# Trunk layer pair: convolution, attention and gated recurrence with seven-product matmuls

A Trainium2 kernel in Tile, and a series of changes to it. Each change is traced through the code, then its result is given.

The first layer builds `mix` rows from convolution and attention, and `w_out` adds their projection into `xa`; `to_h1` then stores `xa` to `xd` and splits its scaled values into high and low parts in `h1`. Two projections (`oi`, `og`) are formed for four `SETS` by a seven-product block scheme: `x_sums` and `x_diff` form combinations of the four quarters of the activations, `items` form those of the weights, and `x_diff` borrows the right halves of `h1[0]` to `h1[7]` for `S3` until `restore` writes them back. Weights pass through the single-buffer slots of `wsp`; `begin(n)` forms items up to `n + 2` and loads items up to `n + 3`, and raw blocks go through the five tags of `ring`. Matrix instructions keep the order of the code, other engines are scheduled by their dependencies, and Python generators in `chains` advance one step per `tick`, so the code order of a read and its write depends on the count of ticks.

## The inputs

The reference program's inputs, by name, type and shape:

~~~text
x: float32 [1, 512, 2048]
ev_norm_g: float32 [1, 2048]
ev_w_in: float32 [1, 2048, 5184]
conv_w: float32 [1, 31, 1024]
conv_b: float32 [1, 1024]
conv_ln_g: float32 [1, 1024]
conv_ln_b: float32 [1, 1024]
mla_q_norm_g: float32 [1, 512]
mla_w_uq: float32 [1, 512, 8, 192]
mla_kv_norm_g: float32 [1, 512]
mla_w_ukv: float32 [1, 512, 8, 256]
ev_w_out: float32 [1, 2048, 2048]
od_norm_g: float32 [1, 2048]
od_w_in: float32 [1, 2048, 8192]
hgrn_lb_logits: float32 [2, 2048]
hgrn_norm_g: float32 [1, 128]
od_w_out: float32 [1, 2048, 2048]
final_norm_g: float32 [2048]
~~~

## The kernel

This version passes the check below. Parts that the changes do not touch are left out, as marked.

~~~python
from contextlib import ExitStack
import concourse.bass as bass
import concourse.tile as tile
from concourse import mybir
from concourse._compat import with_exitstack
F32 = mybir.dt.float32
F32R = mybir.dt.float32r
BF16 = mybir.dt.bfloat16
U8 = mybir.dt.uint8
AF = mybir.ActivationFunctionType
ALU = mybir.AluOpType
AX = mybir.AxisListType
P = 128
S = 512
D = 2048
NK = 16
EPS = 1e-6
CONV_K = 31
QSCALE = 192 ** -0.5
NEG = -1e30
WARM = 11
AHEAD = 2
RATE = 0.67
RATE0 = 0.4
MAN = "PE"
N_WTILES = 224
N_EARLY = 128
LAST = 2 * N_WTILES - NK
SETS = [("oi", 0), ("oi", 1), ("og", 0), ("og", 1)]
V_EVG, V_ODG, V_FING = 0, 16, 32
V_CW = 48
V_CB = V_CW + 8 * CONV_K
V_LNG = V_CB + 8
V_LNB = V_LNG + 8
V_QG = V_LNB + 8
V_KVG = V_QG + 4
V_L0 = V_KVG + 4
V_L1 = V_L0 + 16
V_HG = V_L1 + 16
NV = V_HG + 1
STORES = [0, 4, 8, 12, 14, 16]
@with_exitstack
def trunk(ctx: ExitStack, tc: tile.TileContext, x, w, ws, vec, cst, rope, msk, out, order):
    nc = tc.nc
    dve, act, pool, pe = nc.vector, nc.scalar, nc.gpsimd, nc.tensor
    ctx.enter_context(tc.manual_schedule(engines={getattr(mybir.EngineType, e) for e in MAN.split()}))
    cp = ctx.enter_context(tc.tile_pool(name="cp", bufs=1))
    hp = ctx.enter_context(tc.tile_pool(name="hp", bufs=1))
    wsp = ctx.enter_context(tc.tile_pool(name="wsp", bufs=1))
    sm = ctx.enter_context(tc.tile_pool(name="sm", bufs=4))
    tp = ctx.enter_context(tc.tile_pool(name="tp", bufs=2))
    ectx = ctx.enter_context(ExitStack())
    tpc = [ectx.enter_context(tc.tile_pool(name="tpc", bufs=2)), "c"]
    psm = ctx.enter_context(tc.tile_pool(name="psm", bufs=5, space=bass.MemoryType.PSUM))
    psx = ctx.enter_context(tc.tile_pool(name="psx", bufs=3, space=bass.MemoryType.PSUM))
    def ps_mm():
        return psm.tile([P, S], F32, name="mm", tag="mm")
    def ps_x():
        return psx.tile([P, S], F32, name="aux", tag="aux")
    def tmp(name="t", bufs=None):
        if name == "c":
            return tpc[0].tile([P, S], F32, name=name, tag=tpc[1])
        return tp.tile([P, S], F32, name=name, tag=name, bufs=bufs)
    chains = []
    def spawn(gen):
        chains.append(gen)
        return gen
    hooks = []
    def tick():
        for f in hooks:
            f()
        for g in list(chains):
            if next(g, chains) is chains:
                chains.remove(g)
    def finish(*gens):
        while any(g in chains for g in gens):
            for g in [g for g in chains if g in gens]:
                if next(g, chains) is chains:
                    chains.remove(g)
    nhalf = cp.tile([P, 4], F32, name="nhalf")
    pool.memset(nhalf, -0.5)
    warm = cp.tile([P, 4], F32, name="warm")
    act.activation(warm, nhalf, AF.Tanh)
    wz = cp.tile([P, S], BF16, name="wz", tag="rb")
# ... lines 85 to 88 left out
    vs = cp.tile([P, NV], F32, name="vs")
# ... lines 90 to 92 left out
    def slot(n, dt, name):
        return wsp.tile([P, 2 * S], dt, name=name, tag=f"s{n}")
    def prefetch(parts=1):
        raw = slot(count[1] % 3, F32, "raw")
        n = 2 * S // parts
        for i in range(parts):
            nc.sync.dma_start(raw[:, i * n:(i + 1) * n], w[count[1]][:, i * n:(i + 1) * n])
            if i + 1 < parts:
                yield
        count[1] += 1
        raws.append(raw)
    ready = []
    def prepare():
        n = len(ready)
        if n % 2 == 0 and count[1] == n // 2:
            for _ in prefetch():
                pass
        src = raws[n // 2][:, (n % 2) * S:(n % 2 + 1) * S]
        t = slot(3 + n % 4, F32R, "wq")
        t = (t[:, :S], t[:, S:])
        split_plain(src, *t)
        ready.append(t)
    HI, LO = [2, 0, 1, 6], [3, 4, 5]
    turn = [0, 0]
    items = []
    done = [0, 0]
    pos = [0]
    def hi_slot(dt=F32R):
        turn[0] += 1
        return slot(HI[(turn[0] - 1) % 4], dt, "wh")
    def lo_slot():
        turn[1] += 1
        return slot(LO[(turn[1] - 1) % 3], F32R, "wl")
    class Loaded:
        def __init__(self, src):
            self.src = src
        def first(self):
            self.hi = hi_slot()
            pool.dma_start(self.hi, self.src)
        def second(self):
            self.lo = lo_slot()
            act.activation(self.lo, self.hi.bitcast(F32), AF.Copy, scale=-1.0)
            pool.dma_start(self.lo, self.src, accum_op=ALU.add)
        def part(self, j):
            sl = slice(j * S, (j + 1) * S)
            return self.hi[:, sl], self.lo[:, sl]
    class Kept(Loaded):
        def __init__(self, src, k):
            self.src, self.k = src, k
        def first(self):
            self.raw = hi_slot(F32)
            nc.sync.dma_start(self.raw, self.src)
        def second(self):
            self.t = [htile(self.k + j) for j in range(2)]
            for j in range(2):
                split_plain(self.raw[:, j * S:(j + 1) * S], *self.t[j])
        def part(self, j):
            return self.t[j]
    def step_first(n):
        while done[0] < min(n + 1, len(items)):
            items[done[0]].first()
            done[0] += 1
    def step_second(n):
        while done[1] < min(n + 1, len(items)):
            items[done[1]].second()
            done[1] += 1
    def begin(n):
        step_second(n + 2)
        step_first(n + 3)
        return items[n]
    def next_quarter(key):
        order.append(key)
        n = count[0]
        count[0] = n + 1
        if n < 2 * N_EARLY:
            while len(ready) <= min(n + (AHEAD if n >= 16 else 0), 2 * N_EARLY - 1):
                prepare()
            return ready[n]
        if n % 2 == 0:
            begin(pos[0])
            pos[0] += 1
        return items[pos[0] - 1].part(n % 2)
    def mm3(ps, a, b, asl, bsl, first, last):
        pe.matmul(ps, a[0][:, asl], b[0][:, bsl], start=first, stop=False)
        pe.matmul(ps, a[0][:, asl], b[1][:, bsl], start=False, stop=False)
        pe.matmul(ps, a[1][:, asl], b[0][:, bsl], start=False, stop=last)
    FULL = slice(0, S)
    def blocks(j):
        return slice(j * P, (j + 1) * P)
    def quarter(ps, wq, h, q, nk, sl=FULL):
        for j in range(4):
            k = 4 * q + j
            mm3(ps, wq, h[k], blocks(j), sl, k == 0, k == nk - 1)
    def dense(name, col, h, nk=NK):
        ps = ps_mm()
        for q in range(nk // 4):
            quarter(ps, next_quarter((name, col, q)), h, q, nk)
            tick()
        return ps
    def split_scaled(src, g, hi, lo):
        act.activation(hi, src, AF.Copy, scale=g)
        dve.scalar_tensor_tensor(out=lo, in0=src, scalar=g, in1=hi.bitcast(F32), op0=ALU.mult, op1=ALU.subtract)
    def split_plain(src, hi, lo):
        act.activation(hi, src, AF.Copy)
        dve.tensor_tensor(out=lo, in0=src, in1=hi.bitcast(F32), op=ALU.subtract)
    def add_square(src, acc, k, eng):
        if k == 0:
            act.activation(acc, src, AF.Square)
        else:
            t = tmp("c")[:, :acc.shape[-1]]
            act.activation(t, src, AF.Square)
            eng.tensor_tensor(out=acc, in0=acc, in1=t, op=ALU.add)
    def rstd_chain(acc, n, r, dst, delay=0, scale=None):
        accs = acc if isinstance(acc, tuple) else (acc,)
        nb = accs[0].shape[-1] // P
        for _ in range(delay):
            yield
        ps = ps_x()
        for b in range(nb):
            for i, a in enumerate(accs):
                pe.matmul(ps[:, b:b + 1], a[:, blocks(b)], ones[:, 0:1], start=i == 0, stop=i == len(accs) - 1)
        m = sm.tile([P, 4], F32, name="rm", tag="rm")
        dve.tensor_scalar(m[:, :nb], ps[:, 0:nb], 1.0 / n, EPS, op0=ALU.mult, op1=ALU.add)
        pool.tensor_tensor(out=r[:, :nb], in0=m[:, :nb], in1=nhalf[:, :nb], op=ALU.pow)
        if scale is not None:
            dve.tensor_scalar(r, r, scale, None, op0=ALU.mult)
        yield
        ps = ps_x()
        dg = tmp("c")
        for b in range(nb):
            dve.tensor_scalar(dg[:, blocks(b)], ident, r[:, b:b + 1], None, op0=ALU.mult)
        yield
        for b in range(nb):
            pe.matmul(ps[:, blocks(b)], ones, dg[:, blocks(b)], start=True, stop=True)
        if dst is not None:
            act.activation(dst, ps[:, :nb * P], AF.Copy)
        return ps
    def htile(k):
        return (hp.tile([P, S], F32R, name=f"hh{k}", tag=f"hh{k}"),
                hp.tile([P, S], F32R, name=f"hl{k}", tag=f"hl{k}"))
    def silu2(src, rb, dst):
        z = tmp("z")
        dve.tensor_tensor(out=z, in0=src, in1=rb, op=ALU.mult)
        t = tmp("th", bufs=1)
        act.activation(t, z, AF.Tanh, scale=0.5)
        dve.scalar_tensor_tensor(out=dst, in0=t, scalar=1.0, in1=z, op0=ALU.add, op1=ALU.mult)
        return dst
    acc = cp.tile([P, S], F32, name="acc", tag="acc")
    rb = cp.tile([P, S], F32, name="rb", tag="rb")
    r0 = cp.tile([P, 4], F32, name="r0", tag="r0")
    hT = []
    pcq = [ps_mm() for _ in range(4)]
    with tc.tile_pool(name="x0", bufs=1) as x0:
        xs = []
        def load_x(k, n):
            t = x0.tile([P, n * S], F32, name=f"x{k}")
            nc.sync.dma_start(t, x[:, k:k + n, :].rearrange("p a b -> p (a b)"))
            xs.extend(t[:, j * S:(j + 1) * S] for j in range(n))
        def h0(k):
            h = htile(k)
            split_scaled(xs[k], vs[:, V_EVG + k:V_EVG + k + 1], *h)
            hT.append(h)
        load_x(0, 1)
        pf = prefetch(2)
# ... lines 257 to 265 left out
        cs = cp.tile([P, 256], F32, name="cs")
        nc.sync.dma_start(cs, cst)
        mk = cp.tile([P, 512], U8, name="mk")
# ... lines 269 to 274 left out
        for q in range(4):
            for j in range(4):
# ... lines 277 to 279 left out
                if j == 0:
                    for i in range(1, 4):
                        h0(4 * q + i)
                quarter(pcq[j], wq, hT, q, NK)
                if j == 1:
                    for k in range(4 * q, 4 * q + 4):
                        add_square(xs[k], acc, k, pool)
                    if q == 3:
                        rc0 = spawn(rstd_chain(acc, D, r0, rb, delay=1))
                tick()
        finish(rc0)
    la = cp.tile([P, 16], F32, name="la")
# ... lines 292 to 294 left out
    nla = cp.tile([P, 16], F32, name="nla")
    dve.tensor_scalar(nla, la, -1.0, None, op0=ALU.mult)
    hgn = cp.tile([P, 1], F32, name="hgn")
    dve.tensor_scalar(hgn, vs[:, V_HG:V_HG + 1], -0.5, None, op0=ALU.mult)
    mix = {}
    em = ectx.enter_context(tc.tile_pool(name="em", bufs=1, reuse_waits="tile"))
    cwh = em.tile([P, 8 * CONV_K], F32, name="cwh")
    pool.tensor_scalar(cwh, vs[:, V_CW:V_CW + 8 * CONV_K], 0.5, None, op0=ALU.mult)
    identb = em.tile([P, P], BF16, name="identb")
    act.activation(identb, ident, AF.Copy)
    maskb = em.tile([P, P], BF16, name="maskb")
# ... lines 306 to 308 left out
    dr = ctx.enter_context(tc.tile_pool(name="dr", bufs=1, space=bass.MemoryType.DRAM))
    mctx = ExitStack()
    mp = mctx.enter_context(tc.tile_pool(name="mp", bufs=1, reuse_waits="tile"))
    cr = mp.tile([P, S], F32, name="cr")
    sr = mp.tile([P, S], F32, name="sr")
    rk = mp.tile([P, S], F32, name="rk", tag="qnh")
# ... lines 315 to 317 left out
    def lowrank(name, gcol, a, ps, k):
        c = tmp("z")
        dve.tensor_tensor(out=c, in0=ps, in1=rb, op=ALU.mult)
        h = (mp.tile([P, S], F32R, name=f"{name}h{k}"), mp.tile([P, S], F32R, name=f"{name}l{k}"))
        split_scaled(c, vs[:, gcol + k:gcol + k + 1], *h)
        add_square(c, a, k, dve)
        return h
    aq = tmp("m", bufs=1)
    cq = [lowrank("cq", V_QG, aq, pcq[k], k) for k in range(4)]
    rq = cp.tile([P, 4], F32, name="rq")
    rqb = mp.tile([P, S], F32, name="rqb")
    cqc = spawn(rstd_chain(aq, 512, rq, rqb, 3, QSCALE))
    akv = mp.tile([P, S], F32, name="akv", tag="kTh")
    ckv = [lowrank("ckv", V_KVG, akv, dense("ckv", k, hT), k) for k in range(4)]
    rkv = cp.tile([P, 4], F32, name="rkv")
    rkvb = mp.tile([P, S], F32, name="rkvb")
# ... lines 334 to 342 left out
    kpe = mp.tile([P, S], F32R, name="kpe")
# ... lines 344 to 348 left out
    def attention(h, vr, qpe, kT, qn, gate):
        j = h % 4
        prob = [None] * 4
        def scores(i):
# ... lines 353 to 359 left out
            nm = sm.tile([P, 1], F32, name="nm", tag="nm")
            dve.tensor_reduce(nm, ps[:, :n], axis=AX.X, op=ALU.max, negate=True)
            pr = mp.tile([P, n], F32, name=f"pr{i}", tag=f"pr{i}")
            sn = sm.tile([P, 1], F32, name="sn", tag="sn")
            act.activation(pr, ps[:, :n], AF.Exp, bias=nm, accum_out=sn)
            rs = sm.tile([P, 1], F32, name="rs", tag="rs")
# ... lines 366 to 369 left out
        def transposes(jb):
            pt = ps_x()
            n = (4 - jb) * P
            for i in range(jb, 4):
                pe.transpose(pt[:, blocks(i - jb)], prob[i][:, blocks(jb)], ident)
            pts[jb] = mp.tile([P, n], F32, name=f"pt{jb}", tag=f"pt{jb}")
            act.activation(pts[jb], pt[:, :n], AF.Copy)
        def av(po, jb):
            pe.matmul(po[:, jb * P:], vr[:, jb, blocks(j)], pts[jb], start=jb == 0, stop=jb == 3)
# ... lines 379 to 406 left out
    def stage():
        staged[0] += 1
        i = staged[0] % 2
        return em.tile([P, S], F32, name=f"m{i}", tag=f"m{i}")
    def spill(r, t):
        mix[r] = dr.tile([P, S], F32, name=f"mix{r}")
        nc.sync.dma_start(mix[r], t)
    def conv(c, u):
        while tapping[0] != c:
            yield
        y = cbuf[c > 3 and c % 2 == 0].tile([P, S], F32, name="y", tag="y")
# ... lines 418 to 433 left out
        st = sm.tile([P, 4, 6], F32, name="st", tag="st")
        mv = sm.tile([P, 4, 2], F32, name="mv", tag="mv")
# ... lines 436 to 438 left out
        rs = sm.tile([P, 4], F32, name="rs4", tag="rs4")
        dve.tensor_scalar(rs, mv[:, :, 1], EPS, None, op0=ALU.add)
        pool.tensor_tensor(out=rs, in0=rs, in1=nhalf, op=ALU.pow)
        nb = sm.tile([P, 4], F32, name="nb", tag="nb")
# ... lines 443 to 459 left out
        act.activation(t, yy, AF.Tanh, scale=0.5)
        while c not in gates:
            yield
        a = tmp("c")
        dve.scalar_tensor_tensor(out=a, in0=t, scalar=1.0, in1=yy, op0=ALU.add, op1=ALU.mult)
        m = stage() if c < 4 else cm[0].tile([P, S], F32, name=f"m{c}", tag=f"m{c}")
        dve.scalar_tensor_tensor(out=m, in0=a, scalar=0.25, in1=gates.pop(c), op0=ALU.mult, op1=ALU.mult)
        if c < 4:
            spill(c, m)
        else:
            mix[c] = m
    def start_conv(c, pv, pg):
        v = tmp("c")
        dve.tensor_tensor(out=v, in0=pv, in1=rb, op=ALU.mult)
        z = tmp("z")
        dve.tensor_tensor(out=z, in0=pg, in1=rb, op=ALU.mult)
        t = tmp("th", bufs=1)
        act.activation(t, z, AF.Tanh, scale=0.5)
        u = cbuf[c > 3 and c % 2 == 0].tile([P, S + CONV_K - 1], F32, name="u", tag="u")
        dve.memset(u[:, :CONV_K - 1], 0.0)
        dve.scalar_tensor_tensor(out=u[:, CONV_K - 1:], in0=t, scalar=1.0, in1=v, op0=ALU.add, op1=ALU.mult)
        return spawn(conv(c, u))
    cvs = []
    def conv_in(c):
        pv = dense("av", c, hT)
        cvs.append(start_conv(c, pv, dense("ag", c, hT)))
    def conv_gate(c):
        g = tp.tile([P, S], F32, name="gate", tag="gate", bufs=2)
        gates[c] = silu2(dense("az", c, hT), rb, g)
    def split_tile(name, src):
        t = (mp.tile([P, S], F32R, name=name + "h", tag=name + "h"), mp.tile([P, S], F32R, name=name + "l", tag=name + "l"))
        split_plain(src, *t)
        return t
    att = None
    for g in range(2):
        p1 = dense("qx1", g, cq, nk=4)
        p2 = dense("qx2", g, cq, nk=4)
        t1, t2, t3, t4 = [mp.tile([P, S], F32, name=f"t{i}", tag=f"t{i}") for i in range(4)]
# ... lines 498 to 501 left out
        pbz = dense("bz", 4 * g, hT)
        if att is not None:
            finish(att)
        wv = [next_quarter(("v", g, k)) for k in range(4)]
        vr = mp.tile([P, 4, S], F32, name="vr", tag="vr")
# ... lines 507 to 511 left out
        for j in range(4):
            h = 4 * g + j
            gate = silu2(pbz if j == 0 else dense("bz", h, hT), rb, tp.tile([P, S], F32, name="gate", tag="gate", bufs=2))
# ... lines 515 to 534 left out
    pv = dense("av", 4, hT)
    finish(att)
    mctx.close()
    xctx = ExitStack()
    xa = []
    def open_xa(stack):
        xp = stack.enter_context(tc.tile_pool(name="xp", bufs=1, side="right", reuse_waits="tile"))
        xall = xp.tile([P, NK, S], F32, name="xall")
        xa[:] = [xall[:, k, :] for k in range(NK)]
        return xall
    def load_xa(src):
        for k in range(NK):
            nc.sync.dma_start(xa[k], src[:, k, :])
            yield
            yield
    open_xa(xctx)
    spawn(load_xa(x))
    xd = dr.tile([P, NK, S], F32, name="xd")
    def split_mix(pl, src):
        t = (pl.tile([P, S], F32R, name="mh", tag="mh"), pl.tile([P, S], F32R, name="ml", tag="ml"))
        split_plain(src, *t)
        return t
    def w_out(name, rows, cols, after=None):
        n = len(rows)
        if not len(cols):
            return
        ops = [mix[r] for r in rows]
        for c in cols:
            ps = ps_mm()
            for q in range(n // 4):
                quarter(ps, next_quarter((name, rows[4 * q], c)), ops, q, n)
                tick()
            dve.tensor_tensor(out=xa[c], in0=xa[c], in1=ps, op=ALU.add)
            if after is not None:
                after(c)
    H = S // 2
    acc1 = cp.tile([P, S], F32, name="acc", tag="acc")
    rb1 = cp.tile([P, S], F32, name="rb1", tag="rb")
    r1 = cp.tile([P, 4], F32, name="r1", tag="r0")
    h1 = []
    ph = []
    nring = [0]
    def ring(name):
        nring[0] += 1
        return ph[0].tile([P, 2 * S], F32, name=name, tag=f"r{nring[0] % 5}")
    tsum = {}
    class Formed(Loaded):
        def __init__(self, load, form, after=None):
            self.load, self.form, self.after = load, form, after
        def first(self):
            self.raw = self.load()
        def second(self):
            src = self.form(self.raw)
            self.hi, self.lo = hi_slot(), lo_slot()
            split_plain(src, self.hi, self.lo)
            if self.after is not None:
                self.after(self.raw)
    def t1_raw(s_, m):
        tsum[s_, m] = block(s_, 0, 0, m), block(s_, 0, 1, m)
        return tsum[s_, m]
    def t1_sum(s_, m):
        b11, b12 = tsum[s_, m]
        t = ph[0].tile([P, 2 * S], F32, name="ts", tag=f"ts{m}")
        dve.tensor_tensor(out=t, in0=b12, in1=b11, op=ALU.subtract)
        tsum[s_, m] = t
    def block(s_, r, c, m):
        t = ring("rw")
        nc.sync.dma_start(t, ws[s_, r, c, m])
        return t
    def t2(s_, m, b22):
        t = tsum[s_, m]
        dve.tensor_tensor(out=t, in0=b22, in1=t, op=ALU.subtract)
        return t
    def t4(s_, m):
        t = tsum[s_, m]
        act.activation(t, t, AF.Copy, scale=-1.0)
        pool.dma_start(t, ws[s_, 1, 0, m], accum_op=ALU.add)
    def t3(b12, b22):
        dve.tensor_tensor(out=b12, in0=b22, in1=b12, op=ALU.subtract)
        return b12
    for i in range(N_EARLY, N_EARLY + 8):
        items.append(Loaded(w[i]))
    for s_ in range(len(SETS)):
        for m in range(4):
            items.append(Formed(lambda s_=s_, m=m: t1_raw(s_, m), lambda r: r[0], lambda r, s_=s_, m=m: t1_sum(s_, m)))
            items.append(Formed(lambda s_=s_, m=m: block(s_, 1, 0, m), lambda r: r))
        for m in range(4):
            items.append(Formed(lambda: None, lambda r, s_=s_, m=m: tsum[s_, m]))
            items.append(Formed(lambda s_=s_, m=m: block(s_, 1, 1, m), lambda r, s_=s_, m=m: t2(s_, m, r),
                                lambda r, s_=s_, m=m: t4(s_, m)))
        for m in range(4):
            b22 = {}
            def load3(s_=s_, m=m, b22=b22):
                b22[0] = block(s_, 1, 1, m)
                return b22[0]
            items.append(Formed(load3, lambda r: r))
            items.append(Formed(lambda s_=s_, m=m: block(s_, 0, 1, m), lambda r, b22=b22: t3(r, b22[0])))
        for m in range(4):
            items.append(Formed(lambda: None, lambda r, s_=s_, m=m: tsum[s_, m]))
    def plain(i):
        t = ring("rw")
        nc.sync.dma_start(t, w[i])
        return t
    for i in range(N_EARLY + 8, N_WTILES):
        if i < N_EARLY + 10:
            items.append(Formed(lambda i=i: plain(i), lambda r: r))
        else:
            items.append(Loaded(w[i]) if 2 * i < LAST else Kept(w[i], 2 * i - LAST))
    def decay(h, ps, kn):
        z = tmp("z")
        dve.tensor_tensor(out=z, in0=ps, in1=rb1, op=ALU.mult)
        t = tmp("th", bufs=1)
        act.activation(t, z, AF.Tanh, scale=0.5)
        act.activation(kn, t, AF.Identity, scale=la[:, h:h + 1], bias=nla[:, h:h + 1])
        return kn
    def restore():
        for i in range(2):
            t = ring("xr")
            u = t.rearrange("p (a c) -> p a c", a=4)
            nc.sync.dma_start(u, xd[:, 4 * i:4 * i + 4, H:])
            for j in range(4):
                k = 4 * i + j
                split_scaled(u[:, j, :], vs[:, V_ODG + k:V_ODG + k + 1], h1[k][0][:, H:], h1[k][1][:, H:])
    with ectx as cctx:
        cbuf[1] = cctx.enter_context(tc.tile_pool(name="cv", bufs=1, reuse_waits="tile"))
        sp = cctx.enter_context(tc.tile_pool(name="sp", bufs=9, reuse_waits="tile"))
        cm[0] = cctx.enter_context(tc.tile_pool(name="cm", bufs=1, reuse_waits="tile"))
        rate[0] = RATE
        def split_rows(rows):
            for r in rows:
                t = mix[r]
                if r > 7 or r < 4:
                    t = stage()
                    nc.sync.dma_start(t, mix[r])
                mix[r] = split_mix(sp, t)
                yield
                yield
        b_rows = list(range(8, 16))
        cvs.append(start_conv(4, pv, dense("ag", 4, hT)))
        spl = spawn(split_rows(b_rows))
        for c in range(5, 8):
            conv_in(c)
            conv_gate(c - 1)
            if c > 5:
                finish(spl)
                w_out("ew", b_rows, range(6 * c - 36, 6 * c - 30))
        conv_gate(7)
        w_out("ew", b_rows, range(12, 16))
        finish(spawn(split_rows(range(4))))
        w_out("ew", [0, 1, 2, 3], range(NK))
        finish(*cvs)
        def to_h1(c):
            nc.sync.dma_start(xd[:, c, :], xa[c])
            h = htile(c)
            split_scaled(xa[c], vs[:, V_ODG + c:V_ODG + c + 1], *h)
            add_square(xa[c], acc1, c, pool)
            h1.append(h)
            if c in (10, 11, 13):
                step_first((10, 11, 13).index(c))
            if c in (12, 13, 15):
                step_second((12, 13, 15).index(c))
            if c == 15:
                step_first(3)
        finish(spawn(split_rows(range(4, 8))))
        w_out("ew", [4, 5, 6, 7], range(NK), to_h1)
    sctx = ExitStack()
    fp = sctx.enter_context(tc.tile_pool(name="fp", bufs=1, reuse_waits="tile"))
    xtx = ExitStack()
    xt = xtx.enter_context(tc.tile_pool(name="xt", bufs=1, reuse_waits="tile"))
    tpc[:] = [xt, "c"]
    c1 = spawn(rstd_chain(acc1, D, r1, rb1, 2))
    sums = [(fp.tile([P, 3 * H], F32R, name=f"fh{k}", tag=f"fh{k}"), fp.tile([P, 3 * H], F32R, name=f"fl{k}", tag=f"fl{k}"))
            for k in range(8)]
    def x_sums(k):
        u = xt.tile([P, 2, S], F32, name="xr", tag="xr", bufs=2)
        for a in range(2):
            act.activation(u[:, a, :], xa[k + 8 * a], AF.Copy, scale=vs[:, V_ODG + k + 8 * a:V_ODG + k + 8 * a + 1])
        a11, a21, a12, a22 = u[:, 0, :H], u[:, 0, H:], u[:, 1, :H], u[:, 1, H:]
        q = xt.tile([P, 3 * H], F32, name="xs", tag="xs")
        s1, s2, s4 = [q[:, i * H:(i + 1) * H] for i in range(3)]
        dve.tensor_tensor(out=s1, in0=a21, in1=a22, op=ALU.add)
        dve.tensor_tensor(out=s2, in0=s1, in1=a11, op=ALU.subtract)
        dve.tensor_tensor(out=s4, in0=a12, in1=s2, op=ALU.subtract)
        split_plain(q, *sums[k])
    def x_diff(i):
        t = ring("xr")
        u = t.rearrange("p (a c) -> p a c", a=2)
        nc.sync.dma_start(u, xd[:, 2 * i:2 * i + 2, :])
        for j in range(2):
            k = 2 * i + j
            dve.tensor_tensor(out=u[:, j, :H], in0=u[:, j, :H], in1=u[:, j, H:], op=ALU.subtract)
            split_scaled(u[:, j, :H], vs[:, V_ODG + k:V_ODG + k + 1], h1[k][0][:, H:], h1[k][1][:, H:])
    qd = [dr.tile([P, 2, S], F32, name=f"qd{h}") for h in range(2)]
    for h in range(2):
        ps = dense("oq", h, h1)
        if h == 0:
            for k in range(4):
                x_sums(k)
            finish(c1)
        z = tmp("z")
        dve.tensor_tensor(out=z, in0=ps, in1=rb1, op=ALU.mult)
        nc.sync.dma_start(qd[h][:, 0, :], z)
        ps = dense("of", h, h1)
        if h == 0:
            for k in range(4, 8):
                x_sums(k)
            xctx.close()
            xtx.close()
            ph.append(sctx.enter_context(tc.tile_pool(name="ph", bufs=1, reuse_waits="tile")))
        nc.sync.dma_start(qd[h][:, 1, :], decay(h, ps, tp.tile([P, S], F32, name="gate", tag="gate", bufs=2)))
    def operand(name, k):
        if name in ("A11", "S3"):
            return [t[:, (name == "S3") * H:][:, :H] for t in h1[k]]
        if name in ("A12", "A22"):
            return [t[:, (name == "A22") * H:][:, :H] for t in h1[k + 8]]
        i = ("S1", "S2", "S4").index(name)
        return [t[:, i * H:(i + 1) * H] for t in sums[k]]
    nbank = [0]
    def banks():
        r = []
        for _ in range(2):
            r.append(ps_mm() if nbank[0] % 8 < 5 else ps_x())
            nbank[0] += 1
        return r
    def product(ps, name, m):
        it = begin(pos[0])
        pos[0] += 1
        for j in range(2):
            k = 2 * m + j
            a = operand(name, k)
            for b in range(2):
                mm3(ps[b], a, it.part(j), blocks(b), FULL, k == 0, k == 7)
        tick()
    rh = ph[0].tile([P, 4], F32, name="rh")
    dve.tensor_scalar(rh, r1, 0.5, None, op0=ALU.mult)
    vd = [dr.tile([P, 4, S], F32, name=f"vd{g}") for g in range(4)]
    gd = [dr.tile([P, 4, S], F32, name=f"gd{g}") for g in range(4)]
    def result(s_, col, b, in0, in1):
        name, a = SETS[s_]
        o = tp.tile([P, S], F32, name="z", tag="z") if b % 2 == 0 else tp.tile([P, S], F32, name="gate", tag="gate", bufs=2)
        dve.tensor_tensor(out=o, in0=in0, in1=in1, op=ALU.add)
        if name == "oi":
            act.activation(o, o, AF.Copy, scale=r1[:, b:b + 1])
        else:
            t = tmp("th", bufs=1)
            act.activation(t, o, AF.Tanh, scale=rh[:, b:b + 1])
            dve.scalar_tensor_tensor(out=o, in0=t, scalar=1.0, in1=o, op0=ALU.add, op1=ALU.mult)
        nc.sync.dma_start((vd if name == "oi" else gd)[2 * a + col][:, b, :], o)
    def keep(tag, b):
        return ph[0].tile([P, S], F32, name=tag, tag=f"{tag}{b}")
    for s_ in range(4):
        p1, p2 = banks(), banks()
        for m in range(4):
            product(p1, "A11", m)
            product(p2, "A12", m)
            if s_ == 0 and m % 2:
                x_diff(m // 2)
        v = [keep("v", b) for b in range(2)]
# ... lines 793 to 797 left out
        for m in range(4):
            product(p5, "S1", m)
            product(p6, "S2", m)
            if s_ == 0 and m % 2:
                x_diff(2 + m // 2)
        u = [keep("u", b) for b in range(2)]
        for b in range(2):
            dve.tensor_tensor(out=v[b], in0=v[b], in1=p6[b], op=ALU.add)
        for b in range(2):
            dve.tensor_tensor(out=u[b], in0=v[b], in1=p5[b], op=ALU.add)
        p3, p7 = banks(), banks()
        for m in range(4):
            product(p3, "S4", m)
            product(p7, "S3", m)
        for b in range(2):
            dve.tensor_tensor(out=v[b], in0=v[b], in1=p7[b], op=ALU.add)
        for b in range(2):
            result(s_, 1, b, p3[b], u[b])
        for b in range(2):
            result(s_, 1, 2 + b, p7[b], u[b])
        if s_ == 3:
            restore()
        p4 = banks()
        for m in range(4):
            product(p4, "A22", m)
        for b in range(2):
            result(s_, 0, 2 + b, p4[b], v[b])
    sctx.close()
    hg = ctx.enter_context(tc.tile_pool(name="hg", bufs=1, reuse_waits="tile"))
    op_ = ctx.enter_context(tc.tile_pool(name="op", bufs=7, reuse_waits="tile"))
    tpc[:] = [hg, "pi"]
    xall = open_xa(ctx)
    def hgt(name, shape=(P, S), tag=None):
        return hg.tile(list(shape), F32, name=name, tag=tag or name)
    at = hgt("at", (P, 4, P))
    pool.memset(at, 0.0)
    def blk(t_, half):
        return t_.rearrange("p (n c) -> p n c", c=8)[:, :, half * 4:half * 4 + 4]
    def to_at(ps, groups, cols, m, b0, nb, o):
        n = P // (4 * m)
        ng = len(groups)
        w = nb * m
        src = ps[:, :ng * 192].rearrange("p (g a n c) -> p g a n c", g=ng, a=2, n=n)[:, :, cols[0], :, cols[1] * m:
                                                                                     cols[1] * m + w]
        dst = at[:, groups[0]:groups[-1] + 1, :].rearrange("p g (n c) -> p g n c", c=4 * m)[:, :, :, b0 * m:b0 * m + w]
        msk_ = mk[:, None, o:o + n * w].broadcast_to([P, ng, n * w]).rearrange("p g (n c) -> p g n c", c=w)
        dve.copy_predicated(dst, msk_, src)
    def radix4(X, ks, t, m, ab, o):
        n = S // (4 * m)
        def v4(a):
            return a.rearrange("p (n b c) -> p n b c", b=4, c=m)
        def bc(a, k):
            return a[:, :, :, None].broadcast_to([P, n, k, m])
# ... lines 851 to 873 left out
    def hgrn(h, kn, q, gate):
# ... lines 875 to 938 left out
        ss = sm.tile([P, 4], F32, name="ss", tag="ss")
# ... lines 940 to 946 left out
        rs = sm.tile([P, 4], F32, name="rs4", tag="rs4")
# ... lines 948 to 959 left out
        mix[h] = (op_.tile([P, S], F32R, name="mh", tag="mh"), op_.tile([P, S], F32R, name="ml", tag="ml"))
        split_scaled(pt, hgn[:, 0:1], *mix[h])
    heads = []
    qk = {}
    def qk_tiles(h):
        qk[h] = (hg.tile([P, S], F32, name="q", tag="q", bufs=2), tmp("m", bufs=1) if h % 2 else hgt("kn"))
        return qk[h]
    def start(h):
        gate = tp.tile([P, S], F32, name="gate", tag="gate", bufs=2)
        nc.sync.dma_start(gate.rearrange("p (b c) -> p b c", b=4), gd[h // 4][:, :, blocks(h % 4)])
        q, kn = qk[h]
        heads.append(spawn(hgrn(h, kn, q, gate)))
    for h in range(2):
        for i, t in enumerate(qk_tiles(h)):
            nc.sync.dma_start(t, qd[h][:, i, :])
    SPREAD = {0: [(6, 1, 3), (7, 0, 3), (7, 1, 3), (8, 0, 3), (8, 1, 2), (9, 0, 2)],
              1: [(9, 1, 3), (10, 0, 3), (10, 1, 3), (11, 0, 3), (11, 1, 2), (12, 0, 2)]}
    begun = [2]
    since = [99]
    def begin_chain():
        since[0] += 1
        n = len(heads)
        if n < begun[0] and since[0] >= (8 if n < 5 else 10 if n < 12 else 8):
            since[0] = 0
            start(n)
    hooks.append(begin_chain)
    def out_part(h, i):
        for g, parts in SPREAD.items():
            c = 0
            for part in parts:
                if part[:2] == (h, i):
                    if c == 0:
                        finish(*heads[:4 * g + 4])
                    w_out("ow", list(range(4 * g, 4 * g + 4)), range(c, c + part[2]))
                c += part[2]
    for h in range(2, 16):
        if h == 4:
            spawn(load_xa(xd))
        ps = dense("oq", h, h1)
        q, kn = qk_tiles(h)
        dve.tensor_tensor(out=q, in0=ps, in1=rb1, op=ALU.mult)
        out_part(h, 0)
        decay(h, dense("of", h, h1), kn)
        begun[0] = h + 1
        out_part(h, 1)
    w_out("ow", [8, 9, 10, 11], range(NK))
    assert len(heads) == 16
    finish(*heads)
    wl = [None] * NK
    ops = [mix[r] for r in range(12, 16)]
    def final(half, accs, delay):
        r2 = sm.tile([P, 4], F32, name="r2", tag="r2")
        hs = slice(half * H, half * H + H)
        row = yield from rstd_chain(accs, D, r2, None, delay)
        for c in range(NK):
            if half == 0 and c % 2 == 0:
                yield
            dve.tensor_tensor(out=xa[c][:, hs], in0=xa[c][:, hs], in1=row[:, :H], op=ALU.mult)
            if c + 1 in STORES:
                c0 = STORES[STORES.index(c + 1) - 1]
                nc.sync.dma_start(out[:, c0:c + 1, hs], xall[:, c0:c + 1, hs])
    fin = []
    for half in range(2):
        acc2 = cp.tile([P, S], F32, name="acc", tag=("acc", "rb")[half])[:, :H]
        for c in range(NK):
            if half == 0:
                wl[c] = next_quarter(("ow", 12, c))
            ps = ps_mm()[:, :H]
            sl = slice(half * H, half * H + H)
            quarter(ps, wl[c], ops, 0, 4, sl)
            dve.tensor_tensor(out=xa[c][:, sl], in0=xa[c][:, sl], in1=ps, op=ALU.add)
            if c < NK - 1:
                add_square(xa[c][:, sl], acc2, c, dve)
            else:
                last = tmp("z")[:, :H]
                add_square(xa[c][:, sl], last, 0, dve)
            act.activation(xa[c][:, sl], xa[c][:, sl], AF.Copy, scale=vs[:, V_FING + c:V_FING + c + 1])
            tick()
        fin.append(spawn(final(half, (acc2, last), 2 if half == 0 else 0)))
    finish(*fin)
def _constants():
    import numpy as np
# ... lines 1042 to 1047 left out
    rope = np.stack([np.tile(c, (4, 1)), np.tile(s, (4, 1)), np.concatenate([c, c, -s, s], 0)], 1)
# ... lines 1049 to 1052 left out
    for m in (8, 32):
        for b0, nb, dist in ((1, 3, 1), (2, 2, 2), (3, 1, 3)):
            ok = (si // (4 * m) == ti // (4 * m)) & (si // m + dist == ti // m)
            cols = [t for t in range(P) if b0 <= t % (4 * m) // m < b0 + nb]
            msk[:, o:o + len(cols)] = ok[:, cols]
            o += len(cols)
    return cst, np.ascontiguousarray(rope), msk
def _per_feature(inp):
    import numpy as np
    vec = np.zeros((P, NV), np.float32)
    def put(col, v):
        v = np.asarray(v).reshape(-1, P)
        vec[:, col:col + v.shape[0]] = v.T
# ... lines 1066 to 1080 left out
def _weights(inp, order):
# ... lines 1082 to 1090 left out
    for n, (name, a, q) in enumerate(order):
        if name in cols:
            m, c0 = cols[name]
            b = m[q * 512:(q + 1) * 512, c0 + a * P:c0 + (a + 1) * P].reshape(4, P, P)
        elif name in ("ew", "ow"):
            m = eo if name == "ew" else oo
            b = m[a * P:a * P + 512, q * P:(q + 1) * P].reshape(4, P, P)
        elif name in ("qx1", "qx2"):
            c0 = 128 if name == "qx1" else 160
            b = uq[:, 4 * a:4 * a + 4, c0:c0 + 32].reshape(4, P, P)
        elif name == "qn":
            b = uq[:, a, :128].reshape(4, P, P)
        elif name == "k":
            b = ukv[:, a, :128].reshape(4, P, P)
        else:
            b = ukv[q * P:(q + 1) * P, 4 * a:4 * a + 4, 128:].reshape(P, 4, P).transpose(1, 0, 2)
        w[n // 2, :, n % 2] = b.transpose(1, 0, 2)
    ws = np.zeros((len(SETS), 2, 2, 4, P, 2, S), np.float32)
    for n, (name, a) in enumerate(SETS):
        c0 = {"oi": 4096, "og": 6144}[name] + a * 1024
        b = od[:, c0:c0 + 1024].reshape(2, 4, 2, P, 2, S)
        ws[n] = b.transpose(0, 4, 1, 3, 2, 5)
    return w.reshape(N_WTILES, P, 2 * S), ws.reshape(len(SETS), 2, 2, 4, P, 2 * S)
def kernel(**inputs):
    import numpy as np
    import concourse.bacc as _bacc
    from concourse.bass_utils import run_bass_kernel_spmd as _run
    inp = {k: np.asarray(v) for k, v in inputs.items()}
    nc = _bacc.Bacc("TRN2", target_bir_lowering=False, num_devices=1)
    order = []
    def din(name, shape, dt=F32):
        return nc.dram_tensor(name, list(shape), dt, kind="ExternalInput").ap()
    args = [din("xT", (P, NK, S)), din("w", (N_WTILES, P, 2 * S)), din("ws", (len(SETS), 2, 2, 4, P, 2 * S)), din("vec", (P, NV)), din("cst", (P, 256)),
            din("rope", (P, 3, S)), din("msk", (P, 512))]
    out = nc.dram_tensor("out", [P, NK, S], F32, kind="ExternalOutput").ap()
    with tile.TileContext(nc) as tc:
        trunk(tc, *args, out, order)
    assert len(order) == 2 * N_WTILES
    cst, rope, msk = _constants()
    w, ws = _weights(inp, order)
    arrays = {"xT": np.ascontiguousarray(inp["x"][0].T.reshape(NK, P, S).transpose(1, 0, 2)),
              "w": w, "ws": ws, "vec": _per_feature(inp), "cst": cst, "rope": rope, "msk": msk}
    r = _run(nc, [arrays], core_ids=[0])
# ... lines 1134 to 1136 left out
~~~

## The check

Each version is built for the chip and then run in the instruction-level simulator with its race detector on. The run must end, and the outputs must be finite and agree with the reference within bounds. A version can fail by a data race (a PSUM bank conflict among them), a semaphore race, a deadlock, NaN or inf, wrong values, a read of memory that it has not written, or a refusal by the build. The simulator fills memory that was never written with NaN and refuses most reads of bytes that still belong to an earlier tile. Tile gives a tile its slot at its first write; tiles of one tag take their slots in the order in which the code first writes them, while other ready work may be reordered; a deadlock over slots is found when the kernel is built.

## Change 1, to the kernel above

~~~diff
--- before.py
+++ after.py
@@ -730,7 +730,6 @@
         if h == 0:
             for k in range(4):
                 x_sums(k)
-            finish(c1)
         z = tmp("z")
         dve.tensor_tensor(out=z, in0=ps, in1=rb1, op=ALU.mult)
         nc.sync.dma_start(qd[h][:, 0, :], z)
@@ -738,6 +737,7 @@
         if h == 0:
             for k in range(4, 8):
                 x_sums(k)
+            finish(c1)
             xctx.close()
             xtx.close()
             ph.append(sctx.enter_context(tc.tile_pool(name="ph", bufs=1, reuse_waits="tile")))
@@ -806,6 +806,8 @@
         for b in range(2):
             dve.tensor_tensor(out=u[b], in0=v[b], in1=p5[b], op=ALU.add)
         p3, p7 = banks(), banks()
+        if s_ == 3:
+            restore()
         for m in range(4):
             product(p3, "S4", m)
             product(p7, "S3", m)
~~~

The change moves `finish(c1)` from before the first `z` product to just before `xctx.close()`, and adds a call of `restore()` ahead of the last `S4` and `S3` products while keeping the later one. Two things are to be checked: whether `rb1` is written before the first `z` product reads it, and whether `h1[k][...][:, H:]` holds `S3` whenever `product(p7, "S3", m)` reads it.

`spawn` only appends `rstd_chain(acc1, D, r1, rb1, 2)` to `chains`; each `tick` runs it to its next `yield`. It has five steps: two delays, the sums with `pow`, the `dg` products, and last the matmuls with `act.activation(dst, ps[:, :nb * P], AF.Copy)`, the only write of `rb1`. `dense("oq", 0, h1)` ticks 16 // 4 = 4 times, and `x_sums` does not tick.

So `dve.tensor_tensor(out=z, in0=ps, in1=rb1, op=ALU.mult)` is traced while `rb1` has no writer. The fifth step comes with the first tick of `dense("of", 0, h1)`, and the moved `finish(c1)` finds nothing left to do. No dependency holds a read back for a write that follows it. `rb1` has tag `"rb"` in `cp` with `bufs=1`, so its bytes still belong to `rb`, and the simulator refuses the read.

The added `restore()` is a second fault: for `s_ == 3` it replaces `S3` by A21 before `product(p7, "S3", m)`. It stands behind the whole loop over `h`, so the `rb1` read is met first.

Verdict: it reads memory that it has not written, or goes out of bounds.

Result: the version read memory that it had not written, or went out of bounds.

~~~text
RuntimeError: Attempt to read data for sbuf tensor rb1_4126 (id: 686) accessed memory that's potentially conflicting with
  - rb_102 (line 241, id: 11)
~~~

## Change 2, to the kernel above

~~~diff
--- before.py
+++ after.py
@@ -706,7 +706,7 @@
     sums = [(fp.tile([P, 3 * H], F32R, name=f"fh{k}", tag=f"fh{k}"), fp.tile([P, 3 * H], F32R, name=f"fl{k}", tag=f"fl{k}"))
             for k in range(8)]
     def x_sums(k):
-        u = xt.tile([P, 2, S], F32, name="xr", tag="xr", bufs=2)
+        u = xt.tile([P, 2, S], F32, name="xr", tag="xr")
         for a in range(2):
             act.activation(u[:, a, :], xa[k + 8 * a], AF.Copy, scale=vs[:, V_ODG + k + 8 * a:V_ODG + k + 8 * a + 1])
         a11, a21, a12, a22 = u[:, 0, :H], u[:, 0, H:], u[:, 1, :H], u[:, 1, H:]
~~~

The change gives the `xr` tile of `x_sums` one slot in pool `xt` instead of two. Two things are to be checked: whether every read of one call's `u` is issued before the next call's `act.activation` needs the `xr` slot, and whether the `ph` tiles opened after `xtx.close()` wait for the last accesses to the `xt` bytes they take over.

`u` is written by two `act.activation` calls and read by three `dve.tensor_tensor` calls: `s1` takes `a21` and `a22`, `s2` takes `a11`, `s4` takes `a12`. All stand inside one call, and `split_plain(q, *sums[k])` does not read `u`. The next call's first activation therefore waits for three instructions that precede it in the code. Those need the `xs` slot, which already had one buffer; the previous `q` is freed by the previous call's `split_plain`, which writes tags `fh{k}` and `fl{k}` of its own. No wait points to a later call, so the calls only serialise.

`xt` now holds 4 KiB of `xr`, 3 KiB of `xs` and 2 KiB of `dg` under `"c"`. All eight `x_sums` calls and `finish(c1)`, with the matmuls that read `dg`, stand before `xtx.close()`. `ph` is opened after it with `reuse_waits="tile"`: a first write into those bytes waits for the release of the tiles that had them, and a release depends on every accessor. Both places hold with one `xr` slot.

Verdict: it passes the check.

Result: the version passed the check.

## Change 3, on top of change 2

~~~diff
--- before.py
+++ after.py
@@ -65,10 +65,7 @@
     def spawn(gen):
         chains.append(gen)
         return gen
-    hooks = []
     def tick():
-        for f in hooks:
-            f()
         for g in list(chains):
             if next(g, chains) is chains:
                 chains.remove(g)
@@ -576,7 +573,8 @@
     nring = [0]
     def ring(name):
         nring[0] += 1
-        return ph[0].tile([P, 2 * S], F32, name=name, tag=f"r{nring[0] % 5}")
+        n = nring[0] % (3 if len(ph) == 1 else 5)
+        return ph[n // 3].tile([P, 2 * S], F32, name=name, tag=f"r{n}")
     tsum = {}
     class Formed(Loaded):
         def __init__(self, load, form, after=None):
@@ -594,7 +592,7 @@
         return tsum[s_, m]
     def t1_sum(s_, m):
         b11, b12 = tsum[s_, m]
-        t = ph[0].tile([P, 2 * S], F32, name="ts", tag=f"ts{m}")
+        t = ph[1].tile([P, 2 * S], F32, name="ts", tag=f"ts{m}")
         dve.tensor_tensor(out=t, in0=b12, in1=b11, op=ALU.subtract)
         tsum[s_, m] = t
     def block(s_, r, c, m):
@@ -699,18 +697,18 @@
         w_out("ew", [4, 5, 6, 7], range(NK), to_h1)
     sctx = ExitStack()
     fp = sctx.enter_context(tc.tile_pool(name="fp", bufs=1, reuse_waits="tile"))
-    xtx = ExitStack()
-    xt = xtx.enter_context(tc.tile_pool(name="xt", bufs=1, reuse_waits="tile"))
-    tpc[:] = [xt, "c"]
+    ph.append(sctx.enter_context(tc.tile_pool(name="ph", bufs=1, reuse_waits="tile")))
+    tpc[:] = [ph[0], "c"]
     c1 = spawn(rstd_chain(acc1, D, r1, rb1, 2))
     sums = [(fp.tile([P, 3 * H], F32R, name=f"fh{k}", tag=f"fh{k}"), fp.tile([P, 3 * H], F32R, name=f"fl{k}", tag=f"fl{k}"))
             for k in range(8)]
     def x_sums(k):
-        u = xt.tile([P, 2, S], F32, name="xr", tag="xr")
+        t = ring("xr")
+        u = t.rearrange("p (a c) -> p a c", a=2)
         for a in range(2):
             act.activation(u[:, a, :], xa[k + 8 * a], AF.Copy, scale=vs[:, V_ODG + k + 8 * a:V_ODG + k + 8 * a + 1])
         a11, a21, a12, a22 = u[:, 0, :H], u[:, 0, H:], u[:, 1, :H], u[:, 1, H:]
-        q = xt.tile([P, 3 * H], F32, name="xs", tag="xs")
+        q = ring("xs")[:, :3 * H]
         s1, s2, s4 = [q[:, i * H:(i + 1) * H] for i in range(3)]
         dve.tensor_tensor(out=s1, in0=a21, in1=a22, op=ALU.add)
         dve.tensor_tensor(out=s2, in0=s1, in1=a11, op=ALU.subtract)
@@ -727,21 +725,20 @@
     qd = [dr.tile([P, 2, S], F32, name=f"qd{h}") for h in range(2)]
     for h in range(2):
         ps = dense("oq", h, h1)
-        if h == 0:
-            for k in range(4):
-                x_sums(k)
-            finish(c1)
+        for k in ((0, 1, 2), (5, 6, 7))[h]:
+            x_sums(k)
         z = tmp("z")
         dve.tensor_tensor(out=z, in0=ps, in1=rb1, op=ALU.mult)
         nc.sync.dma_start(qd[h][:, 0, :], z)
+        if h:
+            xctx.close()
+            ph.append(sctx.enter_context(tc.tile_pool(name="ph2", bufs=1, reuse_waits="tile")))
         ps = dense("of", h, h1)
         if h == 0:
-            for k in range(4, 8):
-                x_sums(k)
-            xctx.close()
-            xtx.close()
-            ph.append(sctx.enter_context(tc.tile_pool(name="ph", bufs=1, reuse_waits="tile")))
+            x_sums(3)
+            x_sums(4)
         nc.sync.dma_start(qd[h][:, 1, :], decay(h, ps, tp.tile([P, S], F32, name="gate", tag="gate", bufs=2)))
+    finish(c1)
     def operand(name, k):
         if name in ("A11", "S3"):
             return [t[:, (name == "S3") * H:][:, :H] for t in h1[k]]
@@ -765,7 +762,7 @@
             for b in range(2):
                 mm3(ps[b], a, it.part(j), blocks(b), FULL, k == 0, k == 7)
         tick()
-    rh = ph[0].tile([P, 4], F32, name="rh")
+    rh = ph[1].tile([P, 4], F32, name="rh")
     dve.tensor_scalar(rh, r1, 0.5, None, op0=ALU.mult)
     vd = [dr.tile([P, 4, S], F32, name=f"vd{g}") for g in range(4)]
     gd = [dr.tile([P, 4, S], F32, name=f"gd{g}") for g in range(4)]
@@ -781,7 +778,7 @@
             dve.scalar_tensor_tensor(out=o, in0=t, scalar=1.0, in1=o, op0=ALU.add, op1=ALU.mult)
         nc.sync.dma_start((vd if name == "oi" else gd)[2 * a + col][:, b, :], o)
     def keep(tag, b):
-        return ph[0].tile([P, S], F32, name=tag, tag=f"{tag}{b}")
+        return ph[1].tile([P, S], F32, name=tag, tag=f"{tag}{b}")
     for s_ in range(4):
         p1, p2 = banks(), banks()
         for m in range(4):
@@ -806,6 +803,8 @@
         for b in range(2):
             dve.tensor_tensor(out=u[b], in0=v[b], in1=p5[b], op=ALU.add)
         p3, p7 = banks(), banks()
+        if s_ == 3:
+            restore()
         for m in range(4):
             product(p3, "S4", m)
             product(p7, "S3", m)
@@ -815,8 +814,6 @@
             result(s_, 1, b, p3[b], u[b])
         for b in range(2):
             result(s_, 1, 2 + b, p7[b], u[b])
-        if s_ == 3:
-            restore()
         p4 = banks()
         for m in range(4):
             product(p4, "A22", m)
@@ -972,38 +969,31 @@
     for h in range(2):
         for i, t in enumerate(qk_tiles(h)):
             nc.sync.dma_start(t, qd[h][:, i, :])
-    SPREAD = {0: [(6, 1, 3), (7, 0, 3), (7, 1, 3), (8, 0, 3), (8, 1, 2), (9, 0, 2)],
-              1: [(9, 1, 3), (10, 0, 3), (10, 1, 3), (11, 0, 3), (11, 1, 2), (12, 0, 2)]}
-    begun = [2]
-    since = [99]
-    def begin_chain():
-        since[0] += 1
-        n = len(heads)
-        if n < begun[0] and since[0] >= (8 if n < 5 else 10 if n < 12 else 8):
-            since[0] = 0
-            start(n)
-    hooks.append(begin_chain)
-    def out_part(h, i):
-        for g, parts in SPREAD.items():
-            c = 0
-            for part in parts:
-                if part[:2] == (h, i):
-                    if c == 0:
-                        finish(*heads[:4 * g + 4])
-                    w_out("ow", list(range(4 * g, 4 * g + 4)), range(c, c + part[2]))
-                c += part[2]
+    fills = [(0, 3), (3, 3), (3, 2), (2, 0)]
+    def out_part(h, i, c):
+        g, j = divmod(h - 6, 4)
+        if g not in (0, 1):
+            return c
+        n = fills[j][i]
+        if n and c == 0:
+            finish(*heads[:4 * g + 4])
+        w_out("ow", list(range(4 * g, 4 * g + 4)), range(c, c + n))
+        return (c + n) % NK
+    used = 0
     for h in range(2, 16):
+        start(h - 2)
         if h == 4:
             spawn(load_xa(xd))
         ps = dense("oq", h, h1)
         q, kn = qk_tiles(h)
         dve.tensor_tensor(out=q, in0=ps, in1=rb1, op=ALU.mult)
-        out_part(h, 0)
+        used = out_part(h, 0, used)
         decay(h, dense("of", h, h1), kn)
-        begun[0] = h + 1
-        out_part(h, 1)
-    w_out("ow", [8, 9, 10, 11], range(NK))
-    assert len(heads) == 16
+        used = out_part(h, 1, used)
+    start(14)
+    w_out("ow", [8, 9, 10, 11], range(5))
+    start(15)
+    w_out("ow", [8, 9, 10, 11], range(5, NK))
     finish(*heads)
     wl = [None] * NK
     ops = [mix[r] for r in range(12, 16)]
~~~

The change replaces `xt` with a `ph` split over two pools, spreads `x_sums` over both heads, moves `finish(c1)` after the loop and `restore()` before the last `S4` and `S3` products, and starts heads at fixed points. Two things are to be checked: whether `rb1` is written before the first `z` product reads it, and whether `h1[k][...][:, H:]` holds `S3` through the last `product(p7, "S3", m)`.

`c1` needs five ticks and `dense("oq", 0, h1)` gives four, so the first `z` product precedes the write of `rb1`. `restore()` also replaces `S3` before the last `product(p7, "S3", m)`. Both faults need a run; slots are settled at the build.

With `len(ph) == 1`, `ring` cycles three single-buffer tags. `x_sums(0)` to `x_sums(4)` take tiles 1 to 10. In `dense("oq", 1, h1)`, `begin(5)` calls `step_first(8)`: `t1_raw` takes tiles 11 (`r2`) and 12 (`r0`), which `begin(6)` reads in the next `dense`. In between, the `xs` of `x_sums(5)` wants `r2` and the `xr` of `x_sums(6)` wants `r0`.

Freeing both needs `t1_sum`, which writes `ts0` in `ph[1]`. `hp` 64, `wsp` 28, `fp` 48, `tp` 12, `ph` 14, `xall` 32 and `cp` over 6 KiB leave under 4 of the 208 KiB the Trainium skill (SBUF — State Buffer) calls usable. So `ts0` takes bytes of `xall` and awaits its release, hence the activations of `x_sums(6)`, which await `r0`, held by tile 12. The circle is closed.

Verdict: it deadlocks.

Result: the version deadlocked.

~~~text
DeadlockException: Deadlock detected!
Tile xr_6877 (needed by I-6878, InstActivation from kernel.py::709) is waiting for a slot of tag 'r0' of pool 'ph' (bufs=1); all of that tag's slots are held by rw_6842.
Tile xs_6871 (needed by I-6872, InstTensorTensor from kernel.py::713) is waiting for a slot of tag 'r2' of pool 'ph' (bufs=1); all of that tag's slots are held by rw_6840.
If the tiles on a line above must be live at the same time, raise bufs= for their tag or give some of them another tag.
  line 1116, in kernel: with tile.TileContext(nc) as tc:
~~~
